# A change to a kernel

A Trainium2 kernel in raw Bass. Each change is traced through the code before it is run; then its result is given, and at the end why.

## The inputs

From the reference program:

~~~python
D_MODEL = 1024
BATCH = 1
SEQ = 1024
DEPTH = 1
DEC_BATCH = 8
DEC_SEQ = 1
PAST_LEN = 1024
PAGE_SIZE = 128
DIL_GROUPS = ((128, 1), (512, 4), (2048, 16))
N_GROUPS = len(DIL_GROUPS)
HEADS_PER_GROUP = 4
ATT_HEADS = N_GROUPS * HEADS_PER_GROUP
ATT_HEAD_DIM = 64
ATT_WIDTH = ATT_HEADS * ATT_HEAD_DIM
ATT_OUT_WIDTH = HEADS_PER_GROUP * ATT_HEAD_DIM
ALIBI_EXP = 8.0
DN_HEADS = 4
DN_HEAD_DIM = 128
DN_WIDTH = DN_HEADS * DN_HEAD_DIM
DN_CONV = 4
DN_CHUNK = 64
DT_MIN = 1e-3
DT_MAX = 1e-1
D_FF = 2816
FFN_CONV = 3
DEEPNORM_ALPHA = (2 * DEPTH) ** 0.25
DEEPNORM_BETA = (8 * DEPTH) ** -0.25
LN_EPS = 1e-5
RMS_EPS = 1e-6
OFF_DN_QKV = 3 * ATT_WIDTH
OFF_DN_Z = OFF_DN_QKV + 3 * DN_WIDTH
OFF_DN_BETA = OFF_DN_Z + DN_WIDTH
OFF_DN_A = OFF_DN_BETA + DN_HEADS
OFF_GATE = OFF_DN_A + DN_HEADS
IN_WIDTH = OFF_GATE + 2 * D_MODEL
kernel_name = 'hybrid_dilated_attn_gated_deltanet_convffn_deepnorm_step'
~~~

The reference program's inputs, by name, type and shape:

~~~text
x_prompt: float32 [1, 1024, 1024]
x_sample: float32 [8, 1, 1024]
cache_kv_w128: float32 [1, 8, 128, 2, 4, 64]
cache_kv_w512: float32 [1, 8, 512, 2, 4, 64]
cache_kv_w2048: float32 [1, 8, 1024, 2, 4, 64]
state_dn_conv: float32 [1, 8, 3, 1536]
state_dn_S: float32 [1, 8, 4, 128, 128]
state_ffn_conv: float32 [1, 8, 2, 2816]
w_in: float32 [1, 1024, 6408]
w_dn_conv: float32 [1, 4, 1536]
dn_a_log: float32 [1, 4]
dn_dt_bias: float32 [1, 4]
dn_onorm_w: float32 [1, 128]
w_att_out: float32 [1, 256, 1024]
w_dn_out: float32 [1, 512, 1024]
w_o: float32 [1, 1024, 1024]
ln1_g: float32 [1, 1024]
ln1_b: float32 [1, 1024]
w_up: float32 [1, 1024, 5632]
w_ffn_conv: float32 [1, 3, 2816]
b_ffn_conv: float32 [1, 2816]
w_down: float32 [1, 2816, 1024]
ln2_g: float32 [1, 1024]
ln2_b: float32 [1, 1024]
~~~

## The kernel

This version passes the check below. Parts that the changes do not touch are left out, as marked.

~~~python
import numpy as np
import concourse.bass as bass
from concourse import mybir
from collections import namedtuple
from contextlib import ExitStack
F32 = mybir.dt.float32
F32R = mybir.dt.float32r
ALU = mybir.AluOpType
ACT = mybir.ActivationFunctionType
AX = mybir.AxisListType
P = 128
D_MODEL, SEQ, SAMPLES = 1024, 1024, 8
# ... lines 13 to 16 left out
DN_H, DN_D = 4, 128
# ... lines 18 to 23 left out
OFF_Z = OFF_DN + 3 * DN_H * DN_D
OFF_BA = OFF_Z + DN_H * DN_D
# ... lines 26 to 37 left out
TILES = SEQ // P
# ... lines 39 to 69 left out
HB = P // 2
QB = HB // 2
D_TRI, D_NEG, D_ONE, D_LEV, D_IDQ, D_END = np.cumsum([0, P, P, P, 5 * QB, QB]).tolist()
Later = namedtuple("Later", "sem spent")
def third(j):
    return slice(j * TW, (j + 1) * TW)
def build(nc, I, O):
    ctx = ExitStack()
    with ctx:
        def sem(name):
            return ctx.enter_context(nc.semaphore(name))
        def held(stack, name, shape, dt=F32):
            return stack.enter_context(nc.sbuf_tensor(name, shape, dt))
# ... lines 83 to 98 left out
        ident = cst[:, C_ID:C_ID + P]
# ... lines 100 to 127 left out
        with middle:
# ... lines 129 to 159 left out
            part = ExitStack()
            with part:
                abuf = held(part, "abuf", [P, 3, 4, 66])
                amx = held(part, "amx", [P, 8, 4])
                ao = held(part, "ao", [P, 4, 64])
                of = held(part, "of", [P, 4, P])
                ATm = held(part, "ATm", [P, 2, 4 * P])
                us, XT, S = (held(part, n, [P, 4 * P]) for n in ("us", "XT", "S"))
                Xw, Loff, Yw = (held(part, n, [P, 4, HB]) for n in ("Xw", "Loff", "Yw"))
                LTq, XTq, Lo32, X, Y = (held(part, n, [P, 4, QB]) for n in ("LTq", "XTq", "Lo32", "X", "Y"))
                Lb = [held(part, f"Lb{n}", [P, 4, QB]) for n in range(2)]
                gT = held(part, "gT", [DN_H * TILES, P])
                qkt = held(part, "qkt", [P, 8, P])
                four = lambda ap: ap.rearrange("p (h k) -> p h k", h=4)
                XTf = four(XT[:])
            part = ExitStack()
            with part:
                sS = held(part, "sS", [P, DN_H, SAMPLES, P])
                sin = held(part, "sin", [P, 16, SAMPLES])
                s64 = held(part, "s64", [P, 8, 64])
# ... lines 180 to 185 stand in the diff
            with ExitStack() as zone:
                hf = held(zone, "hf", [P, KT, TOK])
            hl = held(late, "hl", [P, KT, TOK], F32R)
            ab = held(late, "ab", [P, 2 + TOK])
            cc = held(late, "cc", [P, TOK])
            gl = held(late, "gl", [P, TOK])
            fstate = held(late, "fstate", [P, FT, SAMPLES, 2])
# ... lines 193 to 204 left out
        with ExitStack() as part:
            dwh = held(part, "dwh", [P, KT - 1, PIECES[-1] * P], F32R)
            dwl = held(part, "dwl", [P, KT - 1, PIECES[-1] * P], F32R)
            dws = held(part, "dws", [P, KT - 3, PIECES[-1] * P])
        U = ctx.enter_context(nc.psum_tensor("U", [P, 3, 512], F32))
        B34 = ctx.enter_context(nc.psum_tensor("B34", [P, 2, 512], F32))
        B56 = ctx.enter_context(nc.psum_tensor("B56", [P, 2, 512], F32))
        B7 = ctx.enter_context(nc.psum_tensor("B7", [P, 512], F32))
# ... lines 213 to 233 left out
        small_step = sem("small_step")
# ... lines 235 to 247 left out
        ds_in, ds_pe, ds_act, ds_dve, ds_scaled, ds_prod, ds_new, ds_o = (
            sem(n) for n in ("ds_in", "ds_pe", "ds_act", "ds_dve", "ds_scaled", "ds_prod", "ds_new", "ds_o"))
        half_set = sem("half_set")
        v_turned_out, v_spread, half_merged = sem("v_turned_out"), sem("v_spread"), sem("half_merged")
# ... lines 252 to 262 left out
        x_turned, y_done, y_taken, z_done, x_added, zt_done = (
            sem("x_turned"), sem("y_done"), sem("y_taken"), sem("z_done"), sem("x_added"), sem("zt_done"))
        ks_done, r_ready, qs_taken, u_done, u_taken, od_done, o_ready, s_ready = (
            sem("ks_done"), sem("r_ready"), sem("qs_taken"), sem("u_done"), sem("u_taken"), sem("od_done"),
            sem("o_ready"), sem("s_ready"))
        o_squared, o_summed, o_rooted, on_ready, on_done, of_ready, of_high, of_low = (
            sem("o_squared"), sem("o_summed"), sem("o_rooted"), sem("on_ready"), sem("on_done"), sem("of_ready"),
            sem("of_high"), sem("of_low"))
        ae_ready, ae_exp, ao_ready, ao_done, ao_high, ao_low = (
            sem("ae_ready"), sem("ae_exp"), sem("ao_ready"), sem("ao_done"), sem("ao_high"), sem("ao_low"))
        gate_stored, dn_step, shifted, state_stored = (
            [sem("gate_stored0"), sem("gate_stored1")], sem("dn_step"), sem("shifted"), sem("state_stored"))
# ... lines 275 to 280 stand in the diff
        s_sum, s_low_dve, w_sum, evicted, q_step = (
            Later(s, TILES) for s in (decay_weighted, at_ready, r_ready, o_summed, on_ready))
        quad_in, hid_out, res_saved = (Later(s, 16 * TILES) for s in (kq_in, v_in, dn_in))
        res_back = [Later(s, 16 * TILES) for s in (z_in, att_in, g_in)]
        hid_in = [Later(s, n) for s, n in ((dcst_in, 16), (ds_in, 16), (values_in, 80), (samp_in, 112), (kv_stored, 48), (squared, 2 * TILES))]
        def since(eng, s, n):
            eng.wait_ge(s.sem, n + s.spent)
# ... lines 288 to 308 left out
            def link(self, ins):
                self.n += 1
                ins.then_inc(self.s, 1)
                self.eng.wait_ge(self.s, self.base + self.n)
# ... lines 313 to 346 left out
        LO, HI = slice(0, HB), slice(HB, P)
        QUARTER = [slice(n * QB, (n + 1) * QB) for n in range(4)]
        def quarter_blocks(which=range(4)):
            for h in range(DN_H):
                for n in which:
                    yield h, n, QUARTER[n], slice(h * QB, (h + 1) * QB)
        QUARTERS = 18
        LEVELS = 6
        class Beside:
# ... lines 356 to 358 left out
            def run(self, n):
                end = min(self.c + n, QUARTERS * self.units)
                for c in range(self.c, end):
                    x, q = c // QUARTERS, c % QUARTERS
                    if q == 0:
                        self.start_unit(self.u + x, (self.par + x) % 2)
                    self.quarter(self.u + x, (self.par + x) % 2, q // 6, q % 6)
                self.c = end
            def rest(self):
                self.run(QUARTERS * self.units)
# ... lines 369 to 380 left out
        HALF_STATE = SAMPLES // 2 * P
# ... lines 382 to 404 left out
        def two(q):
            return slice(2 * q, 2 * q + 2)
        LN_BANKS = ((B34[:, 0, :], B34[:, 1, :]), (B56[:, 0, :], B56[:, 1, :]), (B34[:, 0, :], B34[:, 1, :]))
# ... lines 408 to 418 left out
        BANK_X, BANK_Y, BANK_Z = B34[:, :, 0:TQ], B56[:, :, 0:TQ], U[:, 0:2, 0:TQ]
        flat = lambda t: t.rearrange("p k t -> p (k t)")
        fp = lambda t: t.bitcast(F32)
        halves = (slice(0, TH), slice(TH, TOK))
        ks_of = (slice(0, KH), slice(KH, KT))
# ... lines 424 to 428 left out
        def place(p):
            n = SLOT[p]
            if n < 4:
                c = slice(n % 2 * KH * P, (n % 2 + 1) * KH * P)
# ... lines 433 to 450 left out
        def _(sp):
# ... lines 452 to 470 left out
            def turned_out(f, par):
                sp.wait_ge(rows_turned, f + 1)
                for q in range(4):
                    dst = tok_scr[bass.ds(f, 1)].squeeze(0).rearrange("(n t) (q e) -> q t n e", t=QB, e=QB)[q]
                    sp.dma_start(dst, pre[QUARTER[q], par, 3:3 + SEQ].rearrange("t (n e) -> t n e", e=QB)).then_inc(
# ... lines 476 to 586 left out
            for h in range(DN_H):
                sp.dma_start(sS[:, h], I["sS"][:, h]).then_inc(state_in[h], 16)
# ... lines 589 to 597 left out
            sp.dma_start(v_scr, vrow[:]).then_inc(v_out.sem, 16)
# ... lines 599 to 606 left out
            def state_out(h):
                sp.wait_ge(ds_new, 2 * h + 2)
                sp.dma_start(O["sS"][:, h], sS[:, h]).then_inc(state_stored, 16)
# ... lines 610 to 699 left out
        def _(pool):
# ... lines 701 to 743 left out
            def key_values(h):
                pool.wait_ge(v_spread, 16)
                pool.wait_ge(ds_dve, 2)
# ... lines 747 to 800 left out
        def _(pe):
# ... lines 802 to 913 left out
            for n in range(18):
                dst = (B34, B56, B7)[n // 8]
                dst = dst[0:SAMPLES, n % 8 // 4, n % 4 * P:(n % 4 + 1) * P] if n < 16 else \
                    B7[0:SAMPLES, (n - 16) * P:(n - 15) * P]
                ins = nc.tensor.matmul(dst, qkv[:, n, SEQ:TOK], ident, start=True, stop=True)
            step(ins)
            beside.run(S_FILLS[0])
            pe.wait_ge(samp_act, 2)
            for n in range(3):
                ins = nc.tensor.matmul(B34[:, n // 2, n % 2 * 256:n % 2 * 256 + 256], cst[0:SAMPLES, C_R:C_FOLD],
                                       sq[:, n, 0, :], start=True, stop=True)
            step(ins)
            beside.run(S_FILLS[1])
# ... lines 927 to 931 left out
            nc.tensor.matmul(B56[0:DN_H * TILES, 0, 0:P], gall.rearrange("p t h -> p (t h)"), tri, start=True,
                             stop=True).then_inc(cf_pe, 1)
            beside.run(S_FILLS[2])
            pe.wait_ge(g_turned, 1)
            pe.wait_ge(samp_dve, 1)
            nc.tensor.matmul(B7[0:4, 0:P], sm[:, 0, :], ident, start=True, stop=True)
            ins = nc.tensor.matmul(B7[0:4, P:P + SAMPLES], sm[0:SAMPLES, 1, :], ident[0:SAMPLES, 0:SAMPLES],
# ... lines 939 to 941 left out
            step(nc.tensor.matmul(B34[0:SAMPLES, 0, 0:4], sm[0:4, 4:6, :].rearrange("p a c -> p (a c)"),
                                  ident[0:4, 0:4], start=True, stop=True))
            pe.wait_ge(samp_dve, 3)
            step(nc.tensor.matmul(B56[:, 0, 0:4], cst[0:SAMPLES, C_R:C_FOLD], sm[0:SAMPLES, 6, :],
                                  start=True, stop=True))
            beside.run(S_FILLS[3])
# ... lines 948 to 951 left out
            for n in range(3):
                nc.tensor.matmul(B7[0:SAMPLES, 0:256], ident[0:SAMPLES, 0:SAMPLES], self_p[:, n, :], start=False,
                                 stop=n == 2)
            nc.tensor.matmul(B7[0:SAMPLES, 256:260], rt[:], sm[:, 7, :], start=True, stop=False)
            for n in range(3):
                ins = nc.tensor.matmul(B7[0:SAMPLES, 256:260], ident[0:SAMPLES, 0:SAMPLES], self_s[:, n, :],
                                       start=False, stop=n == 2)
            step(ins)
            beside.run(S_FILLS[4])
            pe.wait_ge(samp_dve, 5)
            for n in range(2):
                ins = nc.tensor.matmul(B34[:, 1, n * SAMPLES:(n + 1) * SAMPLES], o8[:, n * P:(n + 1) * P],
                                       ident[0:SAMPLES, 0:SAMPLES], start=True, stop=True)
            step(ins)
            beside.rest()
            heads = [(h, slice(h * P, (h + 1) * P)) for h in range(DN_H)]
            def turned(t):
                pe.wait_ge(on_ready, t + 1)
                for h, c in heads:
                    ins = nc.tensor.transpose(B7[:, c], of[:, h, :], ident)
                ins.then_inc(on_done, 1)
            def state_read(t):
# ... lines 974 to 979 left out
                for h, c in heads:
                    nc.tensor.matmul(B34[:, 0, c], dqk[:, t % 2, 4 + h, :], S[:, c], start=True, stop=True)
                for h, c in heads:
                    ins = nc.tensor.matmul(B34[:, 1, c], dqk[:, t % 2, h, :], S[:, c], start=True, stop=True)
                ins.then_inc(ks_done, 1)
            def updates(t):
# ... lines 986 to 988 left out
                for h, c in heads:
                    ins = nc.tensor.matmul(B34[:, 0, c], XT[:, c], us[:, c], start=True, stop=True)
                ins.then_inc(u_done, 1)
            def outputs(t):
# ... lines 993 to 995 left out
                for h, c in heads:
                    nc.tensor.matmul(B34[:, 1, c], ATm[:, t % 2, c], us[:, c], start=True, stop=True)
                for h, c in heads:
                    ins = nc.tensor.matmul(B34[:, 0, c], kd[:, t % 2, h, :], us[:, c], start=True, stop=True)
                ins.then_inc(od_done, 1)
            for i, u, units in tiles():
# ... lines 1002 to 1006 left out
                if i == TILES:
                    state_read(TILES - 1)
                    beside.run(5)
                    updates(TILES - 1)
                    beside.run(3)
# ... lines 1012 to 1015 left out
                beside.run(f_keys)
# ... lines 1017 to 1019 left out
                for h, c in heads:
                    nc.tensor.matmul(B34[:, 0, c], dqk[:, i % 2, 4 + h, :], dqk[:, i % 2, 4 + h, :], start=True, stop=True)
                    ins = nc.tensor.matmul(B34[:, 1, c], dqk[:, i % 2, 4 + h, :], dqk[:, i % 2, h, :], start=True,
                                           stop=True)
                ins.then_inc(front_done, 1)
                beside.run(f_mask)
                beside.run(f_x)
                for lv in range(LEVELS):
                    if lv == 0:
                        pe.wait_ge(x_turned, i + 1)
# ... lines 1030 to 1032 left out
                    if lv < LEVELS - 2:
                        for h, n, r, c in quarter_blocks():
                            ins = nc.tensor.matmul(B56[r, 1, c], Lb[(lv + 1) % 2][r, h, :], X[r, h, :], start=True,
                                                   stop=True)
                    elif lv == LEVELS - 2:
                        for h, n, r, c in quarter_blocks((0, 2)):
                            ins = nc.tensor.matmul(B56[QUARTER[n + 1], 1, c], Lo32[r, h, :], X[r, h, :], start=True,
                                                   stop=True)
                    else:
                        pe.wait_ge(xt_diag, i * 2 + 1)
                        for h in range(DN_H):
                            ins = nc.tensor.matmul(B56[HI, 1, h * HB:(h + 1) * HB], Loff[LO, h, :], Xw[LO, h, :],
                                                   start=True, stop=True)
                    ins.then_inc(y_done, 1)
                    if i > 0 and lv in (1, 3, 4):
                        if lv == 1:
                            beside.run(f_level[lv])
                        (state_read, updates, outputs)[lv // 2 if lv < 4 else 2](i - 1)
                    if lv == 5:
                        beside.run(f_level[lv])
                        pe.wait_ge(ao_ready, i + 1)
                        pe.wait_ge(s_ready, i + 1)
                        for n in range(2):
                            ins = nc.tensor.transpose(B34[:, 0, n * P:(n + 1) * P], ao[:].rearrange(
                                "p h e -> p (h e)")[:, n * P:(n + 1) * P], ident)
                        ins.then_inc(ao_done, 1)
                    if lv not in (1, 5) or i == 0 and lv == 1:
                        beside.run(f_level[lv] + (2 if i == 0 and lv in (1, 3, 4) else 0))
# ... lines 1061 to 1067 left out
                    elif lv == LEVELS - 2:
                        for h, n, r, c in quarter_blocks((1,)):
                            ins = nc.tensor.matmul(B56[r, 0, c], XTq[r, h, :], Y[r, h, :], start=True, stop=True)
                        ins.then_inc(z_done, 1)
                        for h, n, r, c in quarter_blocks((1, 3)):
                            ins = nc.tensor.matmul(B7[QUARTER[n - 1], c], Y[r, h, :], XTq[r, h, :], start=True, stop=True)
# ... lines 1074 to 1078 left out
                    beside.run(f_scan[lv])
                beside.rest()
            beside = Beside(U_BRANCH - BESIDE_SAMPLES, (U_BRANCH - BESIDE_SAMPLES) % 2, BESIDE_SAMPLES, quarter, start_unit)
            beside.run(14)
            pe.wait_ge(of_low, TILES)
            pe.wait_ge(ds_dve, 1)
            nc.tensor.matmul(B34[:, 0, 0:64], dcst[0:SAMPLES, D_ONE:D_ONE + P],
                             sdiag[:].rearrange("s x b h -> s (x b h)"), start=True, stop=True).then_inc(ds_pe, 1)
            beside.run(3)
            pe.wait_ge(ds_act, 2)
            one = dcst[:, D_ONE:D_ONE + 1]
            nc.tensor.matmul(B34[0:64, 1, 0:1], s64[:, 0, :], one, start=True, stop=True).then_inc(ds_pe, 1)
            beside.run(3)
            pe.wait_ge(rs_ready, 1)
            nc.tensor.matmul(B34[:, 1, 64:128], s64[0:64, 1, 0:1].to_broadcast([64, P]), ident[0:64, 0:64], start=True,
                             stop=True).then_inc(ds_pe, 1)
# ... lines 1095 to 1113 stand in the diff
            beside.rest()
            dbank = (B34[:, 0, :], B34[:, 1, :], B56[:, 0, :])
            def branch(f, par, skip_wait):
                u = f + U_BRANCH
                pe.wait_ge(w_lo, u + 1)
                for j in range(THIRDS):
                    if not skip_wait:
# ... lines 1121 to 1144 left out
            def ln_spread(ln, j):
                pe.wait_ge(ln_root, ln * THIRDS + j + 1)
                for w in range(SPOTS):
                    ins = nc.tensor.matmul(spread[j][1][:, w * SPOT:(w + 1) * SPOT],
                                           lst[0:SPOT, j, 8 + w:9 + w].to_broadcast([SPOT, P]), ident[0:SPOT, 0:SPOT],
# ... lines 1150 to 1189 left out
            def first_tile():
                pe.wait_ge(w_lo, U_FFN + 1)
                for j in range(THIRDS):
# ... lines 1193 to 1196 left out
                    for q in range(PAIRS):
                        pe.wait_ge(h_low, j * PAIRS + q + 1)
                        ffn_slice(OPEN_A[j], 0, j, slice(2 * q, 2 * q + 2), q == 0, q == PAIRS - 1)
# ... lines 1200 to 1204 left out
                    ffn_slice(OPEN_B[j], 1, j, slice(0, 2), last=False)
                    if j == 0:
                        ln_stats(0, 2)
                    ffn_slice(OPEN_B[j], 1, j, slice(2, KT), first=False)
# ... lines 1209 to 1223 left out
            def quad_product(w, p):
                weight_low(pe, w, p)
                (wa, wb), (xa, xb), bank = place(p), LEFT[p], INTO[p]
                for q in range(2):
                    for k in range(KH):
                        c, t = slice(k * P, (k + 1) * P), slice(q * TQ, (q + 1) * TQ)
# ... lines 1230 to 1257 left out
            for n, f0, u0, before, x in pieces():
                if f0 + n == FT:
                    break
                if f0 == 0:
                    pe.wait_ge(w_lo, u0 + 1)
                    parts = [(0, (2,)), (1, (2,)), (0, (0, 1)), (1, (0, 1))] + [(n, range(THIRDS)) for n in range(2, KT)]
                    for n, js in parts:
                        k = HID_ORDER[n]
                        since(pe, hid_low_dve, n + 1)
                        c = slice(k * P, (k + 1) * P)
# ... lines 1268 to 1285 left out
            for j, f, s in last_slices():
# ... lines 1287 to 1290 left out
                for k in ks:
                    c = slice(k * P, (k + 1) * P)
# ... lines 1293 to 1301 left out
        def _(act):
# ... lines 1303 to 1306 left out
            def high(u, par):
                act.wait_ge(w_in[par], (u - par) * 8 + 16)
                after(act, slice_done, u * 3 - 3)
                nc.scalar.activation(wh[:, par, :], stage[:, par, :], ACT.Copy).then_inc(w_hi, 1)
            def take(u, j, dst):
                act.wait_ge(slice_done, u * 3 + (j + 1))
                nc.scalar.activation(dst, U[:, j, 0:TW], ACT.Copy).then_inc(taken, 1)
            high(0, 0)
            for i, (a, b) in enumerate(X_PIECES):
                act.wait_ge(x_in[i], 16)
                for k in range(a, b):
                    nc.scalar.activation(xh[:, k, :], xraw[:, k, :], ACT.Copy).then_inc(x_hi, 1)
                if i == 0:
                    act.wait_ge(wba_in, 16)
                    nc.scalar.activation(wbr[:, :, 0:8], wba[:], ACT.Copy).then_inc(wba_split, 1)
# ... lines 1322 to 1338 left out
            for b, par, g, n, prev, kind in blocks_of(act, next_bias):
# ... lines 1340 to 1354 left out
                nc.scalar.activation(vtok[:, par, :], B7[:, 0:256], ACT.Copy).then_inc(v_taken, 1)
# ... lines 1356 to 1366 left out
                if parts == 2:
                    src, dst = B56[:, :, :], pts[:].rearrange("p (a c) k -> p a (c k)", a=2)
                else:
                    src = B56[:].rearrange("p a (c t k) -> p a c t k", t=2, k=P)[:, :, :, 0, :]
                    dst = pts[:].rearrange("p (a c t) k -> p a c t k", a=2, t=2)[:, :, :, 0, :]
                nc.scalar.activation(dst, src, ACT.Copy).then_inc(pt_taken, 1)
# ... lines 1373 to 1399 left out
            nc.scalar.activation(flat[:, 0:1024], B34[0:SAMPLES, :, :], ACT.Copy)
            nc.scalar.activation(flat[:, 1024:2048], B56[0:SAMPLES, :, :], ACT.Copy)
            nc.scalar.activation(flat[:, 2048:2304], B7[0:SAMPLES, 0:256], ACT.Copy).then_inc(samp_act, 1)
            act.wait_ge(samp_act, 1)
            nc.scalar.activation(sq[:, :, 0, :], sq[:, :, 0, :], ACT.Copy, scale=HD ** -0.5).then_inc(samp_act, 1)
            beside.run(S_FILLS[0])
            act.wait_ge(samp_pe, 2)
            nc.scalar.activation(qb[:, 0:2, :], B34[:, 0, :], ACT.Copy)
            nc.scalar.activation(qb[:, 2, :], B34[:, 1, 0:256], ACT.Copy).then_inc(samp_act, 1)
            beside.run(S_FILLS[1])
            act.wait_ge(cf_pe, 1)
            nc.scalar.activation(gT[:], B56[0:DN_H * TILES, 0, 0:P], ACT.Copy).then_inc(g_turned, 1)
# ... lines 1412 to 1415 left out
            nc.scalar.activation(onh[:], cst[:, C_ON:C_ON + 1], ACT.Copy, scale=0.5).then_inc(cf_act, 1)
            beside.run(S_FILLS[2])
# ... lines 1418 to 1432 left out
            beside.run(S_FILLS[3])
            act.wait_ge(cf_dve, 2)
            decay_of(0)
            beside.run(S_FILLS[4])
            act.wait_ge(samp_pe, 7)
            osp = B34[:, 1, 0:2 * SAMPLES].rearrange("p (n b) -> p n b", n=2)
            nc.scalar.activation(oh[:, 0:2, SEQ:TOK], osp, ACT.Copy).then_inc(ao_high, 1)
# ... lines 1440 to 1442 left out
            def decayed_out(t):
                act.wait_ge(ks_done, t + 1)
                after(act, of_low, t)
                for h in range(DN_H):
                    ins = nc.scalar.activation(of[:, h, :], B34[:, 1, h * P:(h + 1) * P], ACT.Identity, bias=0.0,
                                               scale=cf[:, 1, t * DN_H + h:t * DN_H + h + 1])
                ins.then_inc(qs_taken, 1)
            def update_of(t):
                act.wait_ge(u_done, t + 1)
                nc.scalar.activation(us[:], B34[:, 0, :], ACT.Copy, scale=-1.0).then_inc(u_taken, 1)
# ... lines 1453 to 1468 left out
            def out_high(t):
                act.wait_ge(of_ready, t + 1)
                nc.scalar.activation(oh[:, 2:6, t * P:(t + 1) * P], of[:], ACT.Copy).then_inc(of_high, 1)
# ... lines 1472 to 1476 left out
            for i, u, units in tiles():
# ... lines 1478 to 1480 left out
                if i == TILES:
                    out_high(TILES - 2)
                    decayed_out(TILES - 1)
                    beside.run(5)
                    update_of(TILES - 1)
                    beside.run(3)
# ... lines 1487 to 1492 left out
                beside.run(f_keys)
                beside.run(f_mask)
                beside.run(f_x)
                for lv in range(LEVELS):
                    act.wait_ge(y_done, i * LEVELS + (lv + 1))
                    if lv < LEVELS - 1:
                        nc.scalar.activation(Y[:], four(B56[:, 1, 0:4 * QB]), ACT.Copy).then_inc(y_taken, 1)
                    else:
                        nc.scalar.activation(Yw[HI], four(B56[HI, 1, 0:4 * HB]), ACT.Copy).then_inc(y_taken, 1)
                    if lv == LEVELS - 2:
# ... lines 1503 to 1505 left out
                        for n in range(2):
                            nc.scalar.activation(Xw[QUARTER[n], :, n * QB:(n + 1) * QB], X[QUARTER[n]], ACT.Copy)
                        for n in (2, 3):
                            ins = nc.scalar.activation(XTf[QUARTER[n], :, n * QB:(n + 1) * QB], XTq[QUARTER[n]], ACT.Copy)
                        ins.then_inc(xt_diag, 1)
                        for n in (0, 1):
                            ins = nc.scalar.activation(XTf[QUARTER[n], :, n * QB:(n + 1) * QB], XTq[QUARTER[n]], ACT.Copy)
# ... lines 1513 to 1517 left out
                    beside.run(f_level[lv] + (2 if i == 0 and lv in (1, 3, 4) else 0))
# ... lines 1519 to 1521 left out
                    beside.run(f_scan[lv])
# ... lines 1523 to 1533 left out
                nc.scalar.activation(oh[:, 0:2, i * P:(i + 1) * P], B34[:, 0, 0:256].rearrange(
                    "p (n k) -> p n k", n=2), ACT.Copy).then_inc(ao_high, 1)
                if i + 1 < TILES:
                    squares(i + 1)
                beside.rest()
            beside = Beside(U_BRANCH - BESIDE_SAMPLES, (U_BRANCH - BESIDE_SAMPLES) % 2, BESIDE_SAMPLES, quarter, start_unit)
            beside.run(11)
            nc.scalar.activation(babuf[0:SAMPLES, 6, TILES, :], babuf[0:SAMPLES, 1, TILES, :], ACT.Exp).then_inc(
                ds_act, 1)
# ... lines 1543 to 1549 stand in the diff
            nc.scalar.activation(vrow[:], B56[0:32, 1, 0:P], ACT.Copy).then_inc(v_rows.sem, 1)
            beside.rest()
            act.wait_ge(of_ready, TILES + 1)
            nc.scalar.activation(oh[:, 2:6, SEQ:TOK], sof[:], ACT.Copy).then_inc(of_high, 1)
            def merge_high(f):
                for j in range(THIRDS):
                    act.wait_ge(merged, f * 3 + (j + 1))
# ... lines 1557 to 1563 stand in the diff
                ins.then_inc(ds_scaled, 1)
            for f, par, _ in peeled(0, KT):
                high(f + (U_BRANCH + 1), 1 - par)
                if f < DN_H:
                    decay_states(f)
                merge_high(f)
            def square(f, j, s, count):
# ... lines 1571 to 1573 left out
            def affine(ln, j, q):
# ... lines 1575 to 1580 left out
                if ln == 0:
                    act.wait_ge(ln_aff, j * PAIRS + q + 1)
                    act.wait_ge(slice_done, MIX_SLICE + 2 * KT + 4 + 2 * j)
                    nc.scalar.activation(hh[:, two(q), third(j)], acc[:, two(q), third(j)], ACT.Copy).then_inc(h_high, 1)
            def mix_high(f):
                act.wait_ge(w_in[f % 2], (U_MIX + f - f % 2) * 8 + 16)
                nc.scalar.activation(mix_weights(f)[0], by_k(stage[:, f % 2, :]), ACT.Copy).then_inc(w_hi, 1)
            def ffn_high(n):
                act.wait_ge(w_in[n], U_FFN * 8 + 16)
                act.wait_ge(slice_done, MIX_SLICE + 2 * KT + n + 1)
                nc.scalar.activation(wh[:, n, :], stage[:, n, :], ACT.Copy).then_inc(w_hi, 1)
# ... lines 1592 to 1603 left out
            def open_copy(j):
                act.wait_ge(slice_done, U_FFN * 3 + 2 * j + 1)
                nc.scalar.activation(ab[:, 2 + j * TW:2 + (j + 1) * TW], OPEN_A[j], ACT.Copy).then_inc(a_taken, 1)
# ... lines 1607 to 1614 left out
            def plain_copy(j):
                act.wait_ge(slice_done, (U_FFN + 2) * 3 + (j + 1))
                nc.scalar.activation(ab[:, 2 + j * TW:2 + (j + 1) * TW], U[:, j, 0:TW], ACT.Copy).then_inc(a_taken, 1)
            def s_highs(n, i):
                since(act, s_sum, n)
                nc.scalar.activation(s_of(xh, i), s_of(xf, i), ACT.Copy).then_inc(s_high.sem, 1)
            def quad_high(w, p):
# ... lines 1622 to 1633 left out
                nc.scalar.activation(place(p)[0], SOURCE[p][0], ACT.Copy).then_inc(q_high.sem, 1)
            def hidden_high(xs, k):
                nc.scalar.activation(xs[0][:, k, :], xs[2][:, k, :], ACT.Copy).then_inc(hid_high.sem, 1)
            def p1_copy(w):
                since(act, p_done, w * PRODUCTS + 1)
                since(act, evicted, w * EVICTS - 5)
                nc.scalar.activation(p1[:], BANK_X, ACT.Copy).then_inc(p1_taken.sem, 1)
# ... lines 1641 to 1672 left out
            for x in range(2):
                act.wait_ge(w_in[x], (U_DOWN * 8) + 16)
                since(act, p_done, FINAL * PRODUCTS + 2 + 3 * x)
                nc.scalar.activation(wh[:, x, :], stage[:, x, :], ACT.Copy).then_inc(w_hi, 1)
# ... lines 1677 to 1694 left out
            for u in range(U_LAST + 1, U_QUAD):
# ... lines 1696 to 1701 left out
                nc.scalar.activation(dwh[:, n, :], src, ACT.Copy).then_inc(w_hi, 1)
# ... lines 1703 to 1712 left out
        def _(dve):
# ... lines 1714 to 1725 left out
            for j in range(THIRDS):
                src = (B34[0:16, 0, 0:TW], B34[0:16, 1, 0:TW], B56[0:16, 0, 0:TW])[j]
# ... lines 1728 to 1736 left out
            st = Steps(dve, small_step)
            dve.wait_ge(ba_raw, 1)
            dve.wait_ge(consts_in, 16 * N_CONSTS)
            st.link(nc.vector.tensor_tensor(babuf[:, 1], babuf[:, 1], bac[:, 1, :].unsqueeze(1).to_broadcast(
# ... lines 1741 to 1745 left out
            st.link(nc.vector.tensor_scalar(babuf[:, 0], babuf[:, 2], 0.5, 0.5, ALU.mult, ALU.add))
            dve.wait_ge(ba_dve, 1)
            st.link(nc.vector.tensor_scalar(babuf[:, 1], babuf[:, 1], 0.0, None, ALU.max))
            dve.wait_ge(ba_act, 4)
            st.link(nc.vector.tensor_tensor(babuf[:, 1], babuf[:, 1], babuf[:, 5], ALU.add))
# ... lines 1751 to 1863 left out
            st.link(nc.vector.tensor_tensor(ssc[:], ssc[:], sm[:, 8, :].unsqueeze(1).to_broadcast([P, SK, 4]),
                                            ALU.subtract))
            st.link(nc.vector.tensor_tensor(self_s[:], self_s[:], sm[0:SAMPLES, 6, :].unsqueeze(1).to_broadcast(
                [SAMPLES, 3, 4]), ALU.subtract))
            assert st.n == SMALL_S
            dve.wait_ge(samp_act, 4)
            dve.wait_ge(values_in, 16 * 5)
            st.link(nc.vector.tensor_reduce(sm[:, 7, :], ssc[:].rearrange("p k h -> p h k"), AX.X, ALU.add))
            for n, (t, m) in enumerate(CACHED):
                v = sixteen(vals[:, t:t + m])
                st.link(nc.vector.tensor_tensor(v, v, wide(scores(t, m), HD), ALU.mult))
                st.link(nc.vector.tensor_reduce(og[:, n, :], vals[:, t:t + m].rearrange("p t j e -> p e t j"), AX.XY,
# ... lines 1876 to 1881 left out
            st.link(nc.vector.reciprocal(sm[0:SAMPLES, 9, :], B7[0:SAMPLES, 256:260]))
# ... lines 1883 to 1886 left out
            nc.vector.tensor_tensor(ol[:, 0:2, SEQ:TOK], B34[:, 1, 0:2 * SAMPLES].rearrange("p (n b) -> p n b", n=2),
# ... lines 1888 to 1897 left out
            LT4, AT4, ON4 = (heads4(x) for x in (B34[:, 0, :], B34[:, 1, :], B7[:, :]))
            fourth = lambda c: dcst[:, c:c + QB].unsqueeze(1).to_broadcast([P, DN_H, QB])
            lev = lambda n: fourth(D_LEV + n * QB)
            small = lambda n: rn[:, n, :]
            def coefs(t):
                th = slice(t * DN_H, (t + 1) * DN_H)
# ... lines 1904 to 1911 left out
            def query_norms(t):
                dve.wait_ge(squared, t * 2 + 2)
                dn.link(nc.vector.tensor_reduce(small(5), qkt[:, 0:4, :], AX.X, ALU.add))
                dn.link(nc.vector.tensor_scalar(small(6 + t % 2), small(5), 4.0 * DN_D * RMS_EPS,
                                                4.0 * DN_D * RMS_EPS * RMS_EPS, ALU.mult, ALU.add))
            def masks(t):
# ... lines 1918 to 1925 left out
                for r in QUARTER:
# ... lines 1927 to 1932 left out
                nc.vector.transpose(X[:].rearrange("p h k -> p (h k)"), XTq[:].rearrange("p h k -> p (h k)")).then_inc(
                    x_turned, 1)
                for n in (0, 2):
                    r, c = QUARTER[n], QUARTER[n + 1]
# ... lines 1937 to 1940 left out
            def residual(t):
                eg = coefs(t)[1]
                dve.wait_ge(ks_done, t + 1)
# ... lines 1944 to 1946 left out
            def decayed_state(t):
                dve.wait_ge(ks_done, t + 1)
                dn.link(nc.vector.tensor_tensor(heads4(S[:]), heads4(S[:]), per_head(coefs(t)[2]), ALU.mult))
            def new_state(t):
                dve.wait_ge(od_done, t + 1)
                nc.vector.tensor_tensor(S[:], S[:], B34[:, 0, :], ALU.add).then_inc(s_ready, 1)
                dve.wait_ge(qs_taken, t + 1)
                nc.vector.tensor_tensor(of[:], of[:], AT4, ALU.add).then_inc(o_ready, 1)
            def out_norms(t):
                dve.wait_ge(o_squared, t + 1)
                dn.link(nc.vector.tensor_reduce(small(8), sqq[:], AX.X, ALU.add))
                nc.vector.scalar_tensor_tensor(small(9), small(8), 1.0 / DN_D, small(6 + t % 2), ALU.mult, ALU.add).then_inc(
# ... lines 1959 to 1971 left out
            for i, _, _ in tiles():
# ... lines 1973 to 1987 left out
                for lv in range(LEVELS):
# ... lines 1989 to 1993 left out
                    if lv == LEVELS - 2:
                        dve.wait_ge(z_done, i + 1)
                        r = QUARTER[1]
                        nc.vector.tensor_copy(Xw[r, :, 0:QB], four(B56[r, 0, 0:4 * QB])).then_inc(x_added, 1)
                    dve.wait_ge(zt_done, i * LEVELS + (lv + 1))
                    if lv < LEVELS - 2:
                        nc.vector.tensor_tensor(XTq[:], XTq[:], four(B7[:, 0:4 * QB]), ALU.add).then_inc(xt_ready, 1)
# ... lines 2001 to 2003 left out
                    elif lv == LEVELS - 2:
                        after(dve, u_done, i)
                        for n in (0, 2):
                            r = QUARTER[n]
                            ins = nc.vector.tensor_copy(XTf[r, :, (n + 1) * QB:(n + 2) * QB], four(B7[r, 0:4 * QB]))
# ... lines 2009 to 2043 left out
                dve.wait_ge(ao_high, i + 2)
                nc.vector.tensor_tensor(ol[:, 0:2, i * P:(i + 1) * P], B34[:, 0, 0:256].rearrange(
                    "p (n k) -> p n k", n=2), oh[:, 0:2, i * P:(i + 1) * P].bitcast(F32), ALU.subtract).then_inc(ao_low, 1)
                if i + 1 < TILES:
                    key_norms(i + 1)
            dve.wait_ge(of_low, TILES)
            dve.wait_ge(ds_in, 16)
# ... lines 2051 to 2056 stand in the diff
            nc.vector.tensor_scalar(s64[0:64, 1, 0:1], B34[0:64, 1, 0:1], RMS_EPS, None, ALU.add).then_inc(ss_ready, 1)
            st.link(nc.vector.tensor_scalar(s64[:, 3, :].rearrange("p (x h b) -> p x b h", x=2, h=DN_H),
                                            B34[:, 0, 0:64].rearrange("p (x b h) -> p x b h", x=2, h=DN_H), 1.0, None,
                                            ALU.mult))
            dve.wait_ge(ds_pe, 3)
# ... lines 2062 to 2077 stand in the diff
            dve.wait_ge(ds_o, 1)
            dve.wait_ge(ds_pe, 4)
            nc.vector.tensor_scalar(s64[0:32, 1, 1:2], B7[0:32, 128:129], 1.0 / DN_D, RMS_EPS, ALU.mult, ALU.add).then_inc(
# ... lines 2081 to 2087 stand in the diff
            dve.wait_ge(of_high, TILES + 1)
            nc.vector.tensor_tensor(ol[:, 2:6, SEQ:TOK], sof[:], oh[:, 2:6, SEQ:TOK].bitcast(F32),
                                    ALU.subtract).then_inc(of_low, 1)
            dbank = (B34[:, 0, :], B34[:, 1, :], B56[:, 0, :])
            for par in (0, 1):
                dve.wait_ge(gate_stored[par], 16 * TILES)
            dve.wait_ge(of_low, TILES + 1)
            def new_states(h, half):
                since(dve, k_spread, h + 1)
                dve.wait_ge(ds_scaled, h + 1)
                state = sS[:, h, half * (SAMPLES // 2):(half + 1) * (SAMPLES // 2), :].rearrange("p b c -> p (b c)")
                part = (2 * h + half) * HALF_STATE
                nc.vector.tensor_tensor(state, state, v_wide[:, part:part + HALF_STATE], ALU.add).then_inc(ds_new, 1)
            for f, par, i in peeled(0, KT):
# ... lines 2102 to 2115 left out
                for j in range(THIRDS):
                    dve.wait_ge(m_high, f * 3 + (j + 1))
                    x = (slice(None), bass.ds(f, 1), third(j))
# ... lines 2119 to 2180 left out
            def conv_part(st, w3, a, w):
                st.link(nc.vector.tensor_scalar(cc[:, a:a + w], ab[:, a + 2:a + 2 + w], w3[2], None, ALU.mult))
                for k in (1, 0):
                    st.link(nc.vector.scalar_tensor_tensor(cc[:, a:a + w], ab[:, a + k:a + k + w], w3[k], cc[:, a:a + w],
                                                           ALU.mult, ALU.add))
            def conv_samples(st, F, w3):
                state = lambda i: fstate[:, bass.ds(F, 1), :, i].squeeze(1)
                st.link(nc.vector.tensor_scalar(cc[:, SEQ:TOK], ab[:, SEQ + 2:TOK + 2], w3[2], None, ALU.mult))
                st.link(nc.vector.scalar_tensor_tensor(cc[:, SEQ:TOK], state(1), w3[1], cc[:, SEQ:TOK], ALU.mult, ALU.add))
                nc.vector.tensor_scalar(ftails[:, bass.ds(F, 1), :].squeeze(1), ab[:, SEQ:SEQ + 10], 1.0, None, ALU.mult)
                st.link(nc.vector.scalar_tensor_tensor(cc[:, SEQ:TOK], state(0), w3[0], cc[:, SEQ:TOK], ALU.mult, ALU.add))
# ... lines 2192 to 2498 left out
    ins = {name[3:]: nc.dram_tensor(name, a.shape, mybir.dt.from_np(a.dtype), kind="ExternalInput").ap()
           for name, a in arrays.items()}
# ... lines 2501 to 2505 left out
~~~

## The check

Each version is built for the chip and then run in the instruction-level simulator with its race detector on. The run must end, and the outputs must be finite and agree with the reference within bounds. A version can fail by a data race, a semaphore race, a deadlock, NaN or inf, wrong values, a read of memory that it has not written, or a refusal by the build. The simulator fills memory that was never written with NaN and refuses most reads of bytes that still belong to an earlier tile. The race detector takes semaphore waits and drains, with what follows from them, as order. Queue order serves between TensorE's matmuls and transposes, except in the row-tile case below; on another engine it does not order a compute instruction's write after an earlier compute instruction's read, whatever the distance. It also counts as data races, when nothing orders them, two engines on one PSUM bank and 32-partition quadrant, reads included; two matmuls from different row tiles of one tiling mode into one bank and quadrant; and two Pool instructions in which different Q7 cores both read or both write the same 16 partitions, the cores being counted from each operand's start partition. A wait on an engine's compute instruction covers its earlier compute instructions. Most reads of SBUF or PSUM bytes last written under another tensor's name are refused, padding included.

## Change 1, to the kernel above

~~~diff
--- before.py
+++ after.py
@@ -180,6 +180,8 @@
                 vrow = held(part, "vrow", [DN_H * SAMPLES, P])
                 sdiag = held(part, "sdiag", [SAMPLES, 2, SAMPLES, DN_H])
                 sof = held(part, "sof", [P, DN_H, SAMPLES])
+                pairs_qk = held(part, "pairs_qk", [P, 48, 2])
+                reads = held(part, "reads", [P, 2, 512])
         late = ExitStack()
         with late:
             hh = held(late, "hh", [P, KT, TOK], F32R)
@@ -275,6 +277,7 @@
         v_ready, v_rows, v_out = Later(u_taken, TILES), Later(on_done, TILES), Later(decay_sum, TILES)
         k_spread, x_first = Later(decay_exp, TILES), Later(o_squared, TILES)
         p_done = Later(front_done, TILES)
+        rows_read, rows_kept = Later(ks_done, TILES), Later(x_turned, TILES)
         q_high, p1_taken, s_high = (Later(s, TILES) for s in (kd_ready, vp_ready, qs_taken))
         hid_high, hid_low_dve = (Later(s, TILES + 1) for s in (of_high, of_ready))
         q_low, first_low, hid_low_pool = Later(k_rooted, TILES), Later(o_rooted, TILES), Later(rs_ready, 2)
@@ -1095,19 +1098,28 @@
             beside.run(3)
             pe.wait_ge(ds_dve, 2)
             nc.tensor.matmul(B7[:, 64:96], dcst[:, D_ONE:D_ONE + P], s64[:, 4, 0:32], start=True, stop=True)
-            both = s64[:, 2, :].rearrange("p (x c) -> p c x", x=2)
             for h in range(DN_H):
                 pe.wait_ge(state_in[h], 32)
-                for b in range(SAMPLES):
-                    col = h * SAMPLES + b
-                    ins = nc.tensor.matmul(B7[:, 2 * col:2 * col + 2], sS[:, h, b, :], both[:, col, :], start=True, stop=True)
+            for b in range(SAMPLES):
+                for h in range(DN_H):
+                    col, r = h * SAMPLES + b, QUARTER[h]
+                    ins = nc.tensor.matmul(B34[r, b // 4, b % 4 * P:(b % 4 + 1) * P],
+                                           pairs_qk[:, col:col + 16, :].rearrange("p c x -> p (c x)"), sS[:, h, b, :],
+                                           start=True, stop=True)
+            ins.then_inc(rows_read.sem, 1)
+            beside.run(3)
+            since(pe, rows_kept, 2)
+            for b in range(SAMPLES):
+                c = slice(b % 4 * P, (b % 4 + 1) * P)
+                ins = nc.tensor.transpose(B56[:, b // 4, c], reads[:, b // 4, c], ident)
             ins.then_inc(ds_prod, 1)
-            beside.run(4)
+            beside.run(3)
             since(pe, v_ready, 1)
             nc.tensor.transpose(B56[0:32, 1, 0:P], s64[:, 6, 0:32], ident).then_inc(v_turned_out, 1)
+            beside.run(2)
             pe.wait_ge(ds_act, 3)
             nc.tensor.matmul(B7[0:32, 128:129], s64[:, 0, 0:32], one, start=True, stop=True).then_inc(ds_pe, 1)
-            beside.run(4)
+            beside.run(3)
             pe.wait_ge(rs_ready, 2)
             nc.tensor.matmul(B7[:, 160:192], s64[0:32, 1, 1:2].to_broadcast([32, P]), ident[0:32, 0:32], start=True,
                              stop=True).then_inc(ds_pe, 1)
@@ -1543,7 +1555,10 @@
             act.wait_ge(ds_in, 16)
             nc.scalar.activation(s64[:, 0, :], sin[:, 0:8, :].rearrange("p h b -> p (h b)"), ACT.Square,
                                  scale=0.5).then_inc(ds_act, 1)
-            beside.run(14)
+            beside.run(12)
+            since(act, rows_read, 1)
+            nc.scalar.activation(reads[:, 0, :], B34[:, 0, :], ACT.Copy).then_inc(rows_kept.sem, 1)
+            beside.run(6)
             act.wait_ge(ds_o, 1)
             nc.scalar.activation(s64[:, 0, 0:32], s64[:, 6, 32:64], ACT.Square).then_inc(ds_act, 1)
             act.wait_ge(v_turned_out, 1)
@@ -1557,7 +1572,7 @@
                     nc.scalar.activation(xh[:, bass.ds(f, 1), third(j)].squeeze(1), cc[:, third(j)], ACT.Copy,
                                          scale=0.5).then_inc(m_high, 1)
             def decay_states(h):
-                act.wait_ge(ds_prod, 1)
+                since(act, rows_read, 1)
                 for b in range(SAMPLES):
                     col, state = h * SAMPLES + b, sS[:, h, b, :]
                     ins = nc.scalar.activation(state, state, ACT.Copy, scale=s64[:, 3, 32 + col:33 + col])
@@ -2051,6 +2066,7 @@
             dve.wait_ge(ds_act, 2)
             by_b = lambda ap: ap.unsqueeze(1).to_broadcast([SAMPLES, SAMPLES, DN_H])
             eye8 = ident[0:SAMPLES, 0:SAMPLES].unsqueeze(2).to_broadcast([SAMPLES, SAMPLES, DN_H])
+            nc.vector.memset(pairs_qk[:, 32:48, :], 0.0)
             nc.vector.tensor_tensor(sdiag[:, 0], eye8, by_b(babuf[0:SAMPLES, 0, TILES, :]), ALU.mult)
             nc.vector.tensor_tensor(sdiag[:, 1], eye8, by_b(babuf[0:SAMPLES, 6, TILES, :]), ALU.mult).then_inc(ds_dve, 1)
             dve.wait_ge(ds_pe, 2)
@@ -2062,16 +2078,20 @@
             qk = sin[:, 0:8, :].rearrange("p h b -> p (h b)")
             st.link(nc.vector.scalar_tensor_tensor(s64[:, 2, :], qk, 0.5, B34[:, 1, 64:128], ALU.mult, ALU.mult))
             nc.vector.tensor_scalar(s64[:, 5, 0:32], sin[:, 8:12, :].rearrange("p h b -> p (h b)"), 0.5, None, ALU.mult)
-            st.link(nc.vector.tensor_scalar(s64[:, 2, 0:32], s64[:, 2, 0:32], DN_D ** -0.5, None, ALU.mult))
-            nc.vector.tensor_tensor(s64[:, 4, 0:32], s64[:, 2, 0:32], s64[:, 2, 32:64], ALU.mult).then_inc(ds_dve, 1)
+            st.link(nc.vector.tensor_scalar(pairs_qk[:, 0:32, 0], s64[:, 2, 0:32], DN_D ** -0.5, None, ALU.mult))
+            nc.vector.tensor_copy(pairs_qk[:, 0:32, 1], s64[:, 2, 32:64])
+            nc.vector.tensor_tensor(s64[:, 4, 0:32], pairs_qk[:, 0:32, 0], s64[:, 2, 32:64], ALU.mult).then_inc(ds_dve, 1)
             dve.wait_ge(ds_dve, 2)
+            since(dve, rows_read, 1)
+            nc.vector.tensor_copy(reads[:, 1, :], B34[:, 1, :]).then_inc(rows_kept.sem, 1)
             dve.wait_ge(ds_prod, 1)
-            read = B7[:, 0:64].rearrange("p (c x) -> p x c", x=2)
+            hb = lambda ap: ap.rearrange("p (h b) -> p h b", h=DN_H)
+            read = B56[:].rearrange("p t c -> p (t c)").rearrange("p (b h r) -> p r h b", h=DN_H, r=QB)
             strength, decay = s64[:, 3, 0:32], s64[:, 3, 32:64]
-            st.link(nc.vector.tensor_tensor(s64[:, 4, 32:64], read[:, 1, :], decay, ALU.mult))
+            st.link(nc.vector.tensor_tensor(hb(s64[:, 4, 32:64]), read[:, 1], hb(decay), ALU.mult))
+            st.link(nc.vector.tensor_tensor(hb(s64[:, 7, 32:64]), read[:, 0], hb(decay), ALU.mult))
             st.link(nc.vector.tensor_tensor(s64[:, 7, 0:32], s64[:, 5, 0:32], s64[:, 4, 32:64], ALU.subtract))
             nc.vector.tensor_tensor(s64[:, 6, 0:32], s64[:, 7, 0:32], strength, ALU.mult).then_inc(v_ready.sem, 1)
-            st.link(nc.vector.tensor_tensor(s64[:, 7, 32:64], read[:, 0, :], decay, ALU.mult))
             since(dve, v_ready, 1)
             st.link(nc.vector.tensor_tensor(s64[:, 4, 32:64], B7[:, 64:96], s64[:, 6, 0:32], ALU.mult))
             nc.vector.tensor_tensor(s64[:, 6, 32:64], s64[:, 7, 32:64], s64[:, 4, 32:64], ALU.add).then_inc(ds_o, 1)
@@ -2081,7 +2101,6 @@
                 ss_ready, 1)
             dve.wait_ge(ds_pe, 5)
             st.link(nc.vector.tensor_copy(s64[:, 5, 32:64], B7[:, 160:192]))
-            hb = lambda ap: ap.rearrange("p (h b) -> p h b", h=DN_H)
             st.link(nc.vector.tensor_tensor(sof[:], hb(s64[:, 6, 32:64]), hb(s64[:, 5, 32:64]), ALU.mult))
             nc.vector.scalar_tensor_tensor(sof[:], sof[:], onh[:], sin[:, 12:16, :], ALU.mult, ALU.mult).then_inc(
                 of_ready, 1)
~~~

### Trace

1. Hunks in order.
   - Allocation: `pairs_qk` [P,48,2] and `reads` [P,2,512] join the `sS`/`sin`/`s64` stack.
   - Semaphores: `rows_read` reuses `ks_done`, `rows_kept` reuses `x_turned`, both past TILES.
   - PE: 32 matmuls now write 32-partition blocks of B34. Eight transposes go into B56. The `beside.run` counts move.
   - ACT: it copies B34 bank 0 into `reads[:, 0]`, with runs 12 and 6 in place of 14. `decay_states` waits on `rows_read`.
   - DVE: a memset and two writes fill `pairs_qk`, B34 bank 1 is copied, `read` becomes a view of B56, one linked product moves up, and `hb` is defined earlier.

2. Space and overlap. In bytes from the stack base: `sS` 16384, `sin` 512, `s64` 2048, `vrow` 512, `sdiag` 256 and `sof` 128 end at 19840. `pairs_qk` takes 19840 to 20224, and `reads` 20224 to 24320. The sibling stack from `abuf` to `qkt` sums to 27872, so the peak does not grow.

3. Which old bytes lie beneath? By the same sum, `LTq` is 19680 to 20192 and `XTq` starts at 20192. Most of `XTq`, then `Lo32`, `X`, `Y`, `Lb`, `gT` and the start of `qkt` lie under `reads`. Is the early memset ordered after PE and ACT reads of `XTq`? DVE has passed `dve.wait_ge(of_low, TILES)`. The last low half follows `out_high`'s `of_ready` wait, and behind that come `od_done` and PE's last scan. ACT's `XTf` copies precede its last `of_high`, and `ds_act` 2 covers them as well. The printed chain orders the memset.

4. Are the writes to `reads` ordered after the tile loop? Both wait for `rows_read`. PE posts it after its own `of_low` wait and `ds_dve` 2, so earlier PE, ACT and DVE work is covered transitively, including each writer's own earlier reads. The use of `gT` is in left-out lines; it is written before the tile loop, in the sample phase.

5. Is every operand byte of `pairs_qk` written? The stationary slice is `col:col+16`: col 0 reads 0..15, col 15 reads 15..30, col 31 reads 31..46. DVE writes 0..31 at x=0 and x=1 and clears 32..47. The following product increments `ds_dve` to 2, and PE waits for that. The unlinked `tensor_copy` is earlier on the same engine, so the wait covers it. Its source, `s64[:, 2, 32:64]`, was written by a linked instruction. No NaN enters here.

6. Matmul shapes: K=128, M=16*2=32, N=128, output at partitions 0, 32, 64 or 96. These are legal column tiles per the Trainium skill's TensorE page, which ties the column tile to the output's start partition. Bank b//4, columns (b%4)*128. For b=0 the four heads fill bank 0 columns 0..127; for b=4, bank 1 starts; b=7 ends at column 511. All 128 partitions by 1024 columns are written. Each matmul is a whole group, so clearing the written bits loses no sum. Every one uses all rows, so no different row tiles meet here.

7. Does B34 still hold live data? DVE reads `B34[0:64, 1, 0:1]`, `B34[:, 0, 0:64]` and `B34[:, 1, 64:128]` before the increment to `ds_dve` 2. PE's wait closes that. Afterwards ACT reads bank 0 and DVE bank 1, which are different banks. PE touches neither until after `since(pe, rows_kept, 2)`, so the later `dbank` writes are ordered too.

8. Semaphores. `ks_done` gets eight increments from `state_read`, so `rows_read` means 9. `x_turned` gets eight from `masks`, so PE waits for 10, which needs both the ACT and DVE posts in either order. Could a ninth `x_turned` satisfy an old wait early? PE's waits end at 8, long before `rows_read`. The DVE and ACT `ks_done` waits precede `of_low`, which PE has waited on. Neither semaphore has another printed `Later`; some declarations are left out.

9. B56. The transposes read `reads` after both copies. For b=5 the output is bank 1, columns 128..255, and column 32h+m of that block is row m of head h. The flattened view `(b h r)` has size 8*4*32=1024, with r=0 query and r=1 key. At b=5, h=2, r=1 it gives 640+64+1=705, which is bank 1 column 193, i.e. 128+65. The stationary row 1 is x=1 of column `col`, the key. The values match the old `read[:, 1, :]` and `read[:, 0, :]`. Earlier B56 readers, the last of them in the tile loop, are covered by `of_low`.

10. PE later overwrites `B56[0:32, 1, 0:P]` for the v transpose. Is the query row already consumed? The product from `read[:, 0]` now stands before the `v_ready` increment and is linked. PE waits for `v_ready`, so both reads are finished. Leaving this product in its old place would have left its read of B56 unordered against PE's overwrite; the move closes it.

11. DVE operands: each product has one PSUM input and one SBUF input, with [P,4,8] shapes. In `s64[:, 4, 0:32]` both SBUF inputs start at partition 0. Link count here: three links out, three in, so `small_step` is unchanged. `s64[:, 7, 32:64]` stays untouched until its use. `s64[:, 2, 0:32]` is now left unscaled; the printed readers take `pairs_qk`. The `key_values` body is left out; it is named for keys and values, and columns 32:64 are unchanged.

12. Early `decay_states`: ACT rewrites `sS` once PE's 32 reads finish. `rows_read` sits on the last matmul and so covers the reads of all heads. The transposes read only `reads`. `s64[:, 3]` was filled before DVE reached `ds_dve` 2.

13. Deadlock. PE runs 14+3+3=20 quarters before `rows_read`; ACT runs 11+12=23 first. Slice 0 of the second unit ends at quarter index 23, which ACT has not reached. A take at the slice's end therefore asks nothing beyond PE's 20. ACT then continues to 29 quarters; the take for index 23 needs 24 from PE. PE has 23, waits for `rows_kept` (posted by ACT before its run of 6), then reaches 26 and 28. ACT's last index is 28, and slice 1 ends at 29, so it passes and reaches `ds_o`. DVE gives `ds_o` after `ds_prod`, with no need of ACT. Then `ds_act` 3 frees PE. PE reaches 31 before `rs_ready` 2, against 28 before. The placement of takes inside `quarter` is left out.

14. B7. PE's write of `B7[:, 64:96]` precedes `rows_read`. DVE reads it before `ds_o`, and PE next writes B7 after `ds_act` 3, which follows `ds_o`. No overlap.

15. Weighing: no fault is met in the printed lines. The riskiest new access is the full B56 transpose and its DVE reading beside the v transpose, closed by `since(pe, v_ready, 1)` after both linked products. What remains is the unseen beside schedule and unseen users of the aliased bytes. The forecast is a pass.

Verdict before the run: it passes the check (chance of passing: 86 in 100).

### Result

The version passed the check. It also gave the right result on a Trainium2 chip.

## Why change 1 passed

A near version failed with a data race:

~~~text
PsumBankConflict: PSUM bank conflict (core 0): DVE READ(B7) and the earlier PE WRITE(B7) both use PSUM bank 7, partitions 0-31, and nothing orders them: the earlier instruction is PE instruction #5702 and engine DVE is only synchronized with PE instructions through #5689.
Prior Instruction I-6404 :  PE Matmult wait:S[u_taken]>=9 out=[dt.float32@B7_set+256:[[512, 32], [1, 128]]] in=[dt.float32@cst_set:[[434, 128], [1, 128]], dt.float32@s64_set+384:[[512, 128], [1, 32]]] start_tensor_calc=True stop_tensor_calc=True is_transpose=True tile_size=(128, 32) tile_position=(0, 0)  update:S[v_turned_out]++1
[cut]
~~~

From that version to this one:

~~~diff
--- before.py
+++ after.py
@@ -1116,5 +1116,5 @@
             beside.run(3)
             since(pe, v_ready, 1)
-            nc.tensor.transpose(B7[0:32, 256:256 + P], s64[:, 6, 0:32], ident).then_inc(v_turned_out, 1)
+            nc.tensor.transpose(B56[0:32, 1, 0:P], s64[:, 6, 0:32], ident).then_inc(v_turned_out, 1)
             beside.run(2)
             pe.wait_ge(ds_act, 3)
@@ -1563,5 +1563,5 @@
             nc.scalar.activation(s64[:, 0, 0:32], s64[:, 6, 32:64], ACT.Square).then_inc(ds_act, 1)
             act.wait_ge(v_turned_out, 1)
-            nc.scalar.activation(vrow[:], B7[0:32, 256:256 + P], ACT.Copy).then_inc(v_rows.sem, 1)
+            nc.scalar.activation(vrow[:], B56[0:32, 1, 0:P], ACT.Copy).then_inc(v_rows.sem, 1)
             beside.rest()
             act.wait_ge(of_ready, TILES + 1)
@@ -2090,7 +2090,7 @@
             strength, decay = s64[:, 3, 0:32], s64[:, 3, 32:64]
             st.link(nc.vector.tensor_tensor(hb(s64[:, 4, 32:64]), read[:, 1], hb(decay), ALU.mult))
+            st.link(nc.vector.tensor_tensor(hb(s64[:, 7, 32:64]), read[:, 0], hb(decay), ALU.mult))
             st.link(nc.vector.tensor_tensor(s64[:, 7, 0:32], s64[:, 5, 0:32], s64[:, 4, 32:64], ALU.subtract))
             nc.vector.tensor_tensor(s64[:, 6, 0:32], s64[:, 7, 0:32], strength, ALU.mult).then_inc(v_ready.sem, 1)
-            st.link(nc.vector.tensor_tensor(hb(s64[:, 7, 32:64]), read[:, 0], hb(decay), ALU.mult))
             since(dve, v_ready, 1)
             st.link(nc.vector.tensor_tensor(s64[:, 4, 32:64], B7[:, 64:96], s64[:, 6, 0:32], ALU.mult))
~~~

The delicate place is the single transpose output `B56[0:32, 1, 0:P]`. The change makes DVE read rows 0 and 1 of each head's block in both banks of B56 through `read`, and PE then overwrites part of bank 1 with the v transpose. The product from `read[:, 0]` now stands before the `v_ready.sem` increment, beside the one from `read[:, 1]`. PE waits with `since(pe, v_ready, 1)`, so both B56 reads have finished before it writes.

The near version kept the `read[:, 0]` product after that increment and put the transpose in `B7[0:32, 256:256 + P]`. The message names that transpose, the PE instruction waiting for `u_taken` 9 (`v_ready` 1), against a DVE read of B7. By the code the read is the one of `B7[:, 64:96]`: DVE makes it after `v_ready`, with no PE wait since `ds_prod`. The later `B7[0:32, 128:129]` read waits for `ds_pe` 4, which PE posts after the transpose. The columns differ, but the bank and partitions 0-31 are the same.

The rule is in the check and in the Trainium skill's PSUM page: two engines must be ordered by bank and 32-partition quadrant, not by address. Now PE next writes B7 after `pe.wait_ge(ds_act, 3)`, which follows `ds_o` and so the B7 read. The transpose in B56 without the moved product was not run; by the code its read would be unordered too.

The trace in hindsight. The forecast was right. Step 10 decided it, with step 14 closing the B7 pair that the near version hit.

Step 13 is false in its PE counts. "14+3+3=20 quarters before `rows_read`" misses the `beside.run(3)` just before `pe.wait_ge(ds_dve, 2)`; the sum is 14+3+3+3=23. "then reaches 26 and 28" should be 29 and 31, and it has 26, not 23, when it waits for `rows_kept`. "PE reaches 31 before `rs_ready` 2, against 28 before" should be 34 against 31. The ACT counts of 23 and 29 hold, and PE is further ahead than claimed, so ACT's takes still find their slices finished.

Step 13 rested on the left-out `quarter` body and step 11 on the left-out `key_values` body. The pass settles both for this version in the simulator.

To carry over. When a change makes one engine read a PSUM bank that another will overwrite, place every such read before the increment the writer waits for. If the write is moved to another bank instead, check that bank's readers by quadrant, even at disjoint columns.
